# A change to a kernel

A Trainium2 kernel in raw Bass. Each change is traced through the code before it is run; then its result is given, and at the end why.

## The inputs

From the reference program:

~~~python
D_MODEL = 1024
BATCH = 1
SEQ = 512
DEPTH = 1
DEC_BATCH = 8
DEC_SEQ = 4
PAST_LEN = 256
PAGE_SIZE = 128
PLE_DIM = 256
D_FF = 2816
GLA_HEADS = 4
GLA_DK = 64
GLA_DV = 128
GLA_RANK = 16
GLA_GATE_TEMP = 16.0
GLA_CHUNK = 64
SB_HEADS = 8
SB_DH = 64
SB_QBLOCK = 128
SB_BIAS_INIT = -8.0
EPS = 1e-6
GLA_QK_W = GLA_HEADS * GLA_DK
GLA_V_W = GLA_HEADS * GLA_DV
SB_W = SB_HEADS * SB_DH
MIX_WIDTH = GLA_V_W + SB_W
IN_SIZES = (GLA_QK_W, GLA_QK_W, GLA_V_W, GLA_V_W, GLA_RANK, SB_W, SB_W, SB_W)
IN_WIDTH = 2 * GLA_QK_W + 2 * GLA_V_W + GLA_RANK + 3 * SB_W
kernel_name = 'hymba_gla_stickbreak_macaron_decoder_step'
_drawn_inputs = setup_inputs
def setup_inputs(seed: int = 0) -> dict:
    key = jax.random.key(seed)
    ks = jax.random.split(key, 40)
    n_pages = PAST_LEN // PAGE_SIZE
    used = DEC_BATCH * n_pages
    n_pool = used + used // 4
    def nrm(k, shape, scale=1.0):
        return jax.random.normal(k, shape, jnp.float32) * scale
    def gain(k, n):
        return 1.0 + nrm(k, (DEPTH, n), 0.05)
    page_table = jax.random.permutation(ks[0], n_pool)[:used].reshape(DEC_BATCH, n_pages).astype(jnp.int32)
    return {
        'x_prompt': nrm(ks[1], (BATCH, SEQ, D_MODEL)),
        'x_sample': nrm(ks[2], (DEC_BATCH, DEC_SEQ, D_MODEL)),
        'cache_sb_k': nrm(ks[3], (DEPTH, n_pool, PAGE_SIZE, SB_HEADS, SB_DH)),
        'cache_sb_v': nrm(ks[4], (DEPTH, n_pool, PAGE_SIZE, SB_HEADS, SB_DH)),
        'state_gla': nrm(ks[5], (DEPTH, DEC_BATCH, GLA_HEADS, GLA_DK, GLA_DV)),
        'page_table': page_table,
        'p_prompt': nrm(ks[6], (DEPTH, BATCH, SEQ, PLE_DIM)),
        'p_sample': nrm(ks[7], (DEPTH, DEC_BATCH, DEC_SEQ, PLE_DIM)),
        'f1_pre': gain(ks[8], D_MODEL),
        'f1_in': nrm(ks[9], (DEPTH, D_MODEL, 2 * D_FF), D_MODEL ** -0.5),
        'f1_out': nrm(ks[10], (DEPTH, D_FF, D_MODEL), D_FF ** -0.5),
        'f1_post': gain(ks[11], D_MODEL),
        'mix_pre': gain(ks[12], D_MODEL),
        'w_in': nrm(ks[13], (DEPTH, D_MODEL, IN_WIDTH), D_MODEL ** -0.5),
        'gate_w': nrm(ks[14], (DEPTH, GLA_RANK, GLA_QK_W), GLA_RANK ** -0.5),
        'gate_b': nrm(ks[15], (DEPTH, GLA_QK_W), 0.1),
        'gla_norm': gain(ks[16], GLA_DV),
        'sb_norm': gain(ks[17], SB_DH),
        'sb_bias': SB_BIAS_INIT + nrm(ks[28], (DEPTH, SB_HEADS), 0.1),
        'w_out': nrm(ks[18], (DEPTH, MIX_WIDTH, D_MODEL), MIX_WIDTH ** -0.5),
        'mix_post': gain(ks[19], D_MODEL),
        'f2_pre': gain(ks[20], D_MODEL),
        'f2_in': nrm(ks[21], (DEPTH, D_MODEL, 2 * D_FF), D_MODEL ** -0.5),
        'f2_out': nrm(ks[22], (DEPTH, D_FF, D_MODEL), D_FF ** -0.5),
        'f2_post': gain(ks[23], D_MODEL),
        'ple_pre': gain(ks[24], D_MODEL),
        'ple_w_gate': nrm(ks[25], (DEPTH, D_MODEL, D_MODEL), D_MODEL ** -0.5),
        'ple_w_up': nrm(ks[26], (DEPTH, PLE_DIM, D_MODEL), PLE_DIM ** -0.5),
        'ple_post': gain(ks[27], D_MODEL),
    }
def setup_inputs(seed=0):
    import zlib
    import numpy as np
    out = dict(_drawn_inputs(seed))
    spreads = {}
    factors = {'gla_norm': 3.476,
     'sb_bias': 8.0,
     'f2_pre': 2.957,
     'f2_post': 4.226,
     'ple_pre': 19.1,
     'ple_post': 3.482}
    for name, (base, spread) in spreads.items():
        noise = np.random.default_rng([zlib.crc32(name.encode()), seed]).standard_normal(out[name].shape)
        drawn = base * np.exp(spread * noise) if base else spread * noise
        out[name] = __import__('jax').numpy.asarray(drawn.astype(out[name].dtype))
    for name, factor in factors.items():
        out[name] = (out[name] * factor).astype(out[name].dtype)
    return out
~~~

## The kernel

This version passes the check below. Parts that the changes do not touch are left out, as marked.

~~~python
from contextlib import ExitStack
import concourse.bass as bass
from concourse import mybir
F32 = mybir.dt.float32
F32R = mybir.dt.float32r
I32 = mybir.dt.int32
U32 = mybir.dt.uint32
ALU = mybir.AluOpType
ACT = mybir.ActivationFunctionType
P = 128
D_MODEL = 1024
SEQ = 512
# ... lines 13 to 26 left out
GROUPS = (8, 8, 6)
G_FIRST = (0, 8, 16)
G_MAX = max(GROUPS)
PLAIN = 4
BLOCK = 4 * P
N_STEP = F_TILES - PLAIN
SLOT = 8 * 256
# ... lines 34 to 44 left out
class Step:
    def __init__(self, c, i=0):
        self.c, self.i = c, i
        self.n = c + 2 * i
    def parity(self, base):
        return (base + self.c) % 2
    def half(self, base):
        return (base + self.c) // 2 + self.i
def steps(eng, first, end, body):
    pairs = (end - first) // 2
    if pairs > 1:
        with eng.Fori(0, pairs) as i:
            body(Step(first, i))
            body(Step(first + 1, i))
    elif pairs:
        body(Step(first))
        body(Step(first + 1))
    if (end - first) % 2:
        body(Step(end - 1))
def plan():
    at, w, t = {}, 0, 0
    parts = []
    for name in ("f1", "f2"):
        for n, g in enumerate(GROUPS):
# ... lines 69 to 81 left out
def build(nc, a, o):
    at = plan()
    widths = []
    for name in ("f1", "f2"):
        for g in GROUPS:
# ... lines 87 to 93 left out
    with ctx:
# ... lines 95 to 101 left out
        raw = sb("raw", [P, 2, SLOT])
        with nc.sbuf_tensor("w_hi", [P, 2, SLOT], F32R) as w_hi, nc.sbuf_tensor("w_lo", [P, 2, SLOT], F32R) as w_lo:
            pass
        hold_w = sb("hold_w", [P, 2, 2, SLOT])
# ... lines 106 to 175 left out
        sb_z = [scratch(extra_flat, 0, [P, 1280]), raw[:, first_slot, 0:1280], scratch(spare[0], 0, [P, 1280]),
                scratch(extra_flat, 2560, [P, 1280]), scratch(dead, 2560, [P, 1280]), raw[:, other_slot, 0:1280],
# ... lines 178 to 225 left out
        att = [scratch(raw[:, slot, :], KD * P, [P, 8, P]) for slot in (first_slot, other_slot)]
# ... lines 227 to 253 left out
        names = """vec_in x_page_in0 x_page_in1 x_page_in2 x_page_in3 x_page_in4 x_page_in5 x_page_in6 x_page_in7 first_hi first_lo small_in first_in0 first_in1 first_in2 table_in page_in0 page_in1 page_in2 page_in3 page_in4 page_in5 page_in6 page_in7 vpage_in8 vpage_in9 vpage_in10 vpage_in11 vpage_in12 vpage_in13 vpage_in14 vpage_in15
            state_in p_in raw_in0 raw_in1 out_done masks_made pool_step
            split_hi split_lo psum_full psum_free0 psum_free1 vec_ready
            a_hi_ready a_lo_ready sq_ready sq_used rstd_ready
            sum_full sum_free upd_ready x_ready g_ready silu_ready h_raw h_hi_ready h_lo_ready
            p_hi_ready p_lo_ready
            z_full z_out z_masked abs_ready e_ready soft_log sp_ready c_full d_ready w_ready o_full o_out
            setup_new zs_full zs_out n_out
            la_full la_sum la_abs la_log la_soft_ready cum_ready
            eb_ready qe_ready kl_diff kl_exp kl_ready klt_full klt_out klb_ready last_ready
# ... lines 264 to 270 stand in the diff
        page_in = [sig[f"page_in{n}"] for n in range(8)]
        vpage_in = [sig[f"x_page_in{n}" if n < KD else f"vpage_in{n}"] for n in range(16)]
        W0 = {n: v[0] for n, v in at.items()}
        T0 = {n: v[1] for n, v in at.items()}
        SQ_BASE = {0: 0, 1: 8, 3: 15, 5: 21, 7: 28}
        SUMMED = {0: 8, 1: 7, 3: 6, 5: 7, 7: 6}
        A_BASE = [0, 8, 24, 32, 48]
        sum_quad = {0: (T0["f1_up0"] + 1) % 2, 1: (T0["f1_down2"] + KD - 1) % 2, 2: T0["in"] % 2,
                    3: T0["f2_up0"] % 2, 4: T0["f2_up0"] % 2, 5: (T0["f2_down2"] + KD - 1) % 2, 6: T0["gate"] % 2,
                    7: T0["end"] % 2}
        EDGES = {0: "in", 1: "f2_up0", 2: "gate"}
# ... lines 282 to 285 left out
        PLACED = {W0["in"] + 2: (w_extra[:, 2560:2688], w_extra[:, 2688:2816]),
                  W0["rest"]: (w_extra[:, 0:KD * P], w_extra[:, KD * P:2 * KD * P]),
                  W0["gate"] + 1: (h_flat[1][:, 0:SLOT], h_flat[1][:, SLOT:2 * SLOT]),
                  W0["gate"] + 2: slot_pair(W0["embed"]), W0["gate"] + 3: slot_pair(W0["gate"])}
        a_flat = [t_[:].rearrange("p k t -> p (k t)") for t_ in (a_hi, a_lo)]
        for name in ("f1_down2", "f2_down2"):
            for n in range(3):
                PLACED[W0[name] + 5 + n] = tuple(t_[:, 1280 * n:1280 * (n + 1)] for t_ in a_flat)
        tail_flat = b_tail[:].rearrange("p a b k t -> p (a b k t)")
        PLACED[W0["out"] + 2] = (h_flat[0][:, 4 * T:4 * T + SLOT], h_flat[1][:, 0:SLOT])
        PLACED[W0["out"] + 3] = (tail_flat[:, 0:SLOT], tail_flat[:, SLOT:2 * SLOT])
        PLACED[W0["f2_up0"] + 2] = tuple(t_[:, 4 * T:4 * T + SLOT] for t_ in h_flat)
        def placed(name, st):
            w = W0[name] + st.c
            return PLACED.get(w, slot_pair(w)) if isinstance(st.i, int) else slot_pair(w)
        def w_cols(name, first, n):
            part = W0[f"{name}_up0"] % 2
            half, c = (part + first // 4) % 2, first % 4 * BLOCK
            return w_hi[:, half, c:c + n * BLOCK], w_lo[:, half, c:c + n * BLOCK]
        def w_sums(name):
            return hold_w[:, :, W0[f"{name}_up0"] % 2, 3 * BLOCK:4 * BLOCK], sq_flat[:, 0:2 * BLOCK]
        def step_no(name, st):
            base = STEP_FIRST[name[:2]] - PLAIN + G_FIRST[int(name[-1])]
            return base + st.n
# ... lines 310 to 316 left out
        def full(eng, t, quad_free=None):
            eng.wait_ge(sig["psum_full"], t + 1)
        def ticket(st, name):
            base = T0[name]
            return base + st.n, st.parity(base), st.half(base)
        def embed_ticket(s_):
            return T0["embed"] + s_ - 1 if s_ else T0["embed_first"]
# ... lines 324 to 328 left out
        def _(sp):
            def load(w, slot, parts, wait=True):
                if wait:
                    sp.wait_ge(sig["split_lo"], w - 1)
                for dst, src in parts:
                    sp.dma_start(dst, src).then_inc(raw_in[slot], 16)
            def up(name, g0):
                def parts(st, slot):
                    src = a[f"{name}_in"][bass.ds(g0 + st.n, 1)].rearrange("a p n -> p (a n)")
                    return [(raw[:, slot, c * 1024:(c + 1) * 1024], src[:, c * 1024:(c + 1) * 1024]) for c in range(2)]
                return parts
            def down(name, g0, g):
                def parts(st, slot):
                    src = a[f"{name}_out"][bass.ds(st.n, 1)].rearrange("a p n -> p (a n)")
                    n = g * P // 2
                    return [(raw[:, slot, c * n:(c + 1) * n], src[:, g0 * P + c * n:g0 * P + (c + 1) * n]) for c in range(2)]
                return parts
            def packed(src, at_):
                def parts(st, slot):
                    v_ = src[bass.ds(at_(st), 1)].rearrange("a p n -> p (a n)")
                    return [(raw[:, slot, c * 1024:(c + 1) * 1024], v_[:, c * 1024:(c + 1) * 1024]) for c in range(2)]
                return parts
            def stage(name, n, parts, first=0):
                w0 = W0[name]
                steps(sp, first, n, lambda st: load(w0 + st.n, st.parity(w0), parts(st, st.parity(w0))))
            def pages():
# ... lines 355 to 360 left out
                full(sp, T0["rest"] + REST - 1)
# ... lines 362 to 366 left out
                def out_weight(n):
                    w = W0["out"] + n
# ... lines 369 to 393 left out
            stage("f1_up0", GROUPS[0], first, first=2)
            for name in ("f1", "f2"):
                for n, (g0, g) in enumerate(zip(G_FIRST, GROUPS)):
# ... lines 397 to 399 left out
                if name == "f1":
                    stage("in", 2, packed(a["w_in"], lambda st: st.n))
                    w = W0["in"] + 2
                    load(w, w % 2, [(raw[:, w % 2, c * 64:(c + 1) * 64], a["w_glr"][:, c * 64:(c + 1) * 64]) for c in range(2)])
                    for n in range(REST):
                        w = W0["rest"] + n
                        load(w, w % 2, [(raw[:, w % 2, c * 512:(c + 1) * 512], a["w_rest"][n][:, c * 512:(c + 1) * 512])
# ... lines 407 to 411 left out
            w = W0["embed"]
            load(w, w % 2, [(raw[:, w % 2, k * D_MODEL:(k + 1) * D_MODEL], a["ple_w_up"][:, k, :]) for k in range(2)])
# ... lines 414 to 426 left out
        def _(pe):
# ... lines 428 to 480 left out
            def edge_last(b, rhs, n_k, tiles, ready=None):
# ... lines 482 to 484 left out
                weights(W0[name] + c)
                open_ticket(t, quad, use)
                for half in range(2):
# ... lines 488 to 495 left out
                    last.then_inc(sig["psum_full" if half else "half_full"], 1)
            def edge_first(b, stage_no, sums=True):
                name = EDGES[b]
                both = [(ticket(Step(c), name), placed(name, Step(c))) for c in range(2)]
                weights(W0[name] + 1)
                for (t, quad, use), pair in both:
                    open_ticket(t, quad, use)
                for half in range(2):
                    for k in range(KD):
                        pe.wait_ge(sig["a_lo_ready"], A_BASE[stage_no] + 8 * half + k + 1)
                        for (t, quad, use), pair in both:
                            last = dense_half(quad, pair, 2, k, KD, (a_hi, a_lo), half)
                            if half and k == KD - 1:
                                last.then_inc(sig["psum_full"], 1)
# ... lines 510 to 513 left out
            def edge_second(b, width=P):
# ... lines 515 to 517 left out
                weights(W0[name] + 2)
# ... lines 519 to 527 left out
                last.then_inc(sig["psum_full"], 1)
            def product(name, n, tiles, n_k, rhs, ready=None, first=0, loop=None, end=None):
                def body(st, ready=None):
                    t, quad, use = ticket(st, name)
                    weights(W0[name] + st.n)
                    open_ticket(t, quad, use)
                    dense(quad, placed(name, st), tiles, n_k, rhs, ready).then_inc(sig["psum_full"], 1)
                if not first:
                    body(Step(0), ready)
                    first = 1
                if end is None:
                    steps(pe, first, n, body)
                    return
                steps(pe, first, loop, body)
                for c in range(loop, end):
                    body(Step(c))
            def first_up(ready):
                st = Step(0)
                t, quad, use = ticket(st, "f1_up0")
                open_ticket(t, quad, use)
                dense(quad, placed("f1_up0", st), 2, KD, A, ready).then_inc(sig["psum_full"], 1)
                st = Step(1)
                t, quad, use = ticket(st, "f1_up0")
                weights(W0["f1_up0"] + 1)
                open_ticket(t, quad, use)
                dense(quad, placed("f1_up0", st), 2, KD, A, only=0)
                first_sum()
                pe.wait_ge(sig["sum_free"], 1)
                dense(quad, placed("f1_up0", st), 2, KD, A, only=1).then_inc(sig["psum_full"], 1)
# ... lines 557 to 568 left out
            def embed(s_):
                t, slot = embed_ticket(s_), W0["embed"] % 2
                weights(W0["embed"])
# ... lines 572 to 575 left out
                for k in range(2):
                    for c in range(2):
                        for n, (wt, act) in enumerate(((w_hi, p_hi), (w_hi, p_lo), (w_lo, p_hi))):
                            for half in range(2):
                                col = k * D_MODEL + (2 * s_ + c) * P
                                last = mm(PS[:, 4 * (t % 2) + 2 * c + half, 0:HALF], wt[:, slot, col:col + P],
# ... lines 582 to 585 left out
                last.then_inc(sig["psum_full"], 1)
            def plain_end(name):
                st = Step(PLAIN - 1)
                t, quad, use = ticket(st, f"{name}_up0")
                weights(W0[f"{name}_up0"] + st.n)
                open_ticket(t, quad, use)
                dense(quad, placed(f"{name}_up0", st), 2, KD, A, gone=sig["a_gone"]).then_inc(sig["psum_full"], 1)
            def up_mixed(name, first, n):
                f = name[:2]
                def body(st, blocks=None):
                    t, quad, use = ticket(st, name)
                    m = step_no(name, st)
                    def part(slot, b, bank, start, stop):
                        if blocks is not None:
                            pe.wait_ge(sig["t_lo"], blocks + b + 1)
                        wt, act = w_cols(f, slot, 1), B_PAIR[b]
                        for k in range(4):
                            for i, (w_, a_) in enumerate(((wt[0], act[0]), (wt[0], act[1]), (wt[1], act[0]))):
                                last = mm(PS[:, 4 * quad + bank, 0:HALF], w_[:, k * P:(k + 1) * P], a_[:, k, :],
                                          start=(start and k == 0 and i == 0), stop=(stop and k == 3 and i == 2),
                                          skip_group_check=True)
                        return last
                    weights(W0[name] + st.n)
                    open_ticket(t, quad, use)
                    part(0, 0, 0, True, False).then_inc(sig["product_done"], 1)
                    part(1, 1, 2, True, True)
                    part(2, 2, 1, True, True).then_inc(sig["product_done"], 1)
                    pe.wait_ge(sig["mix_lo"], 2 * m + 1)
                    part(4, 3, 3, True, False).then_inc(sig["product_done"], 1)
                    pe.wait_ge(sig["snap_ready"], 3 * m + 1)
                    part(5, 4, 0, False, False).then_inc(sig["product_done"], 1)
                    pe.wait_ge(sig["mix_lo"], 2 * m + 2)
                    pe.wait_ge(sig["snap_ready"], 3 * m + 2)
                    part(6, 5, 3, False, True).then_inc(sig["product_done"], 1)
                    pe.wait_ge(sig["snap_ready"], 3 * m + 3)
                    part(7, 6, 0, False, True).then_inc(sig["psum_full"], 1)
                if first:
                    body(Step(first), 7 * (f == "f2"))
                    first += 1
                steps(pe, first, n, body)
            def ffn(name, b, first):
                up_mixed(f"{name}_up0", PLAIN, GROUPS[0])
                product(f"{name}_down0", KD, 1, GROUPS[0], H, h_tiles(first))
                up_mixed(f"{name}_up1", 0, GROUPS[1])
                product(f"{name}_down1", KD, 1, GROUPS[1], H, h_tiles(first + G_FIRST[1]))
                up_mixed(f"{name}_up2", 0, GROUPS[2])
                product(f"{name}_down2", KD, 1, GROUPS[2], H, h_tiles(first + G_FIRST[2]), loop=5, end=KD - 1)
                edge_last(b, H, GROUPS[2], 1)
            pe.wait_ge(sig["masks_made"], 1)
            first_up(a_tiles(0))
            product("f1_up0", PLAIN - 1, 2, KD, A, first=2)
# ... lines 637 to 640 left out
            def rest_tile(n):
# ... lines 642 to 645 left out
                dense(quad, placed("rest", st), 1, KD, A).then_inc(sig["psum_full"], 1)
# ... lines 647 to 750 left out
            def z_unit(n):
                banks_ = unit_banks(n)
                if n in (0, 1, 3):
                    t = T0["rest"] + REST - (3, 2, None, 1)[n]
# ... lines 755 to 880 left out
            def head_sum(i):
                t = T0["merge"] + i
# ... lines 883 to 899 left out
                last.then_inc(sig["psum_full"], 1)
# ... lines 901 to 908 left out
            def sample_sums():
                pe.wait_ge(psum_free[T0["merge"] % 2], T0["merge"] // 2 + 1)
# ... lines 911 to 917 left out
            for quad in range(2):
                pe.wait_ge(psum_free[quad], (T0["merge"] + 1 - quad) // 2)
# ... lines 920 to 970 left out
            pe.wait_ge(psum_free[(T0["merge"] + 2) % 2], (T0["merge"] + 2) // 2 + 1)
# ... lines 972 to 1001 left out
        def _(act):
            fn = nc.scalar.activation
            def split_into(pair, nxt, name, width):
                w0 = W0[name]
                slot = nxt.parity(w0)
                act.wait_ge(raw_in[slot], 32 * (nxt.half(w0) + slot))
                fn(pair[0][:, 0:width], raw[:, slot, 0:width], ACT.Copy).then_inc(sig["split_hi"], 1)
            def split(st, name, t):
                nxt = Step(st.c + 1, st.i)
                if t is not None:
                    act.wait_ge(sig["psum_full"], t)
                split_into(slot_pair(W0[name] + nxt.c), nxt, name, widths[W0[name] + nxt.c])
            def split_edge(name, c, t):
                st = Step(c)
                act.wait_ge(sig["psum_full"], t)
                split_into(placed(name, st), st, name, widths[W0[name] + c])
# ... lines 1018 to 1075 left out
            def stage(name, n, body, first=0, end=None, follow=None):
                def one(st):
                    t, quad, use = ticket(st, name)
                    split(st, name, t)
                    body(st, t, quad, use)
# ... lines 1081 to 1083 left out
                if end is None:
                    steps(act, first, n - 1, one)
                    if follow is None:
                        one(Step(n - 1))
                    else:
                        t, quad, use = ticket(Step(n - 1), name)
                        act.wait_ge(sig["psum_full"], t)
                        mix_front(follow, Step(0))
                        mix_begin(follow, Step(0))
                        body(Step(n - 1), t, quad, use)
                else:
                    steps(act, first, end, one)
            def up(name):
                def body(st, t, quad, use):
                    up_gate(name, st)
                    up_high(name, st)
                return body
# ... lines 1101 to 1104 left out
            def up_high(name, st):
                n = up_base[name] + st.n
                act.wait_ge(sig["h_raw"], n + 1)
                fn(h_hi[:, bass.ds(st.n, 1), :].rearrange("p a t -> p (a t)"), flat(us),
                   ACT.Copy).then_inc(sig["h_hi_ready"], 1)
            def mix_front(name, st):
                w0, slot = W0[name], st.parity(W0[name])
# ... lines 1112 to 1118 stand in the diff
                    dst = dst.rearrange("p (a n) -> p a n", a=2)
                fn(dst, src, ACT.Copy).then_inc(sig["mix_hi"], 1)
            def snap(name, st, n):
                t, quad, use = ticket(st, name)
                act.wait_ge(sig["product_done"], 5 * step_no(name, st) + (1, 3, 4)[n])
                dst = (s_row[:, 0:HALF], s45, s_row[:, HALF:T])[n]
                src = PS[:, 4 * quad + 1:4 * quad + 4:2, 0:HALF] if n == 1 else PS[:, 4 * quad, 0:HALF]
                fn(dst, src, ACT.Copy).then_inc(sig["snap_ready"], 1)
            def mix_begin(name, st):
                act.wait_ge(sig["psum_full"], ticket(st, name)[0])
                mix_high(name, st, 0)
            def block_high(f, n):
                act.wait_ge(*((sig["b_made"], 8 * f + 8) if n < 2 else (sig["t_made"], 4 * f + 4)))
                fn(B_PAIR[n][0], B_RAW[n], ACT.Copy).then_inc(sig["t_hi"], 1)
            def plain_end(name):
                f, up0, st, first = int(name == "f2"), f"{name}_up0", Step(PLAIN - 1), Step(PLAIN)
                act.wait_ge(sig["psum_full"], ticket(st, up0)[0])
                mix_front(up0, first)
                for n in range(3, 6):
                    act.wait_ge(sig["a_gone"], 3 * f + n - 2)
# ... lines 1139 to 1145 left out
            def up_mixed(name, first, n):
                def body(st, last=False, begun=False):
                    if not begun:
                        snap(name, st, 0)
                    act.wait_ge(sig["product_done"], 5 * step_no(name, st) + 2)
                    nxt = Step(st.c + 1, st.i)
                    if last:
                        split(st, name, None)
                    else:
                        mix_front(name, nxt)
                    snap(name, st, 1)
                    snap(name, st, 2)
                    if not last:
                        mix_high(name, nxt, 0)
                    up_gate(name, st)
                    if not last:
                        act.wait_ge(sig["psum_full"], ticket(nxt, name)[0])
                        mix_high(name, nxt, 1)
                    up_high(name, st)
                if first:
                    body(Step(first), begun=True)
# ... lines 1167 to 1169 left out
                steps(act, first, n - 1, body)
                body(Step(n - 1), last=True)
# ... lines 1172 to 1176 left out
            def down1(j):
                def body(st, t, quad, use):
                    act.wait_ge(psum_free[quad], use + 1)
                    n = SQ_BASE[j] + st.n
                    act.wait_ge(sig["sq_used"], n - 1)
                    fn(sq[:, st.parity(0), :], y[:, bass.ds(st.n, 1)].rearrange("p k a t -> p (k a t)"),
                       ACT.Square).then_inc(sig["sq_ready"], 1)
                return body
            def ffn(name, b, after):
                j = 2 * b + 1
                up_mixed(f"{name}_up0", PLAIN, GROUPS[0])
                stage(f"{name}_down0", KD, down0, follow=f"{name}_up1")
                up_mixed(f"{name}_up1", 0, GROUPS[1])
                stage(f"{name}_down1", KD, lambda st, t, quad, use: None, follow=f"{name}_up2")
                up_mixed(f"{name}_up2", 0, GROUPS[2])
# ... lines 1192 to 1206 left out
            for c0, c1, landed in FIRST:
                act.dma_start(raw[:, 0, c0:c1], a["f1_in"][0][:, c0:c1]).then_inc(landed, 16)
            act.wait_ge(sig["vec_in"], 16)
            for k in range(KD):
# ... lines 1211 to 1213 left out
                if k < 3:
                    c0, c1, landed = FIRST[k]
                    act.wait_ge(landed, 16)
                    fn(w_hi[:, 0, c0:c1], raw[:, 0, c0:c1], ACT.Copy).then_inc(sig["first_hi" if k < 2 else "split_hi"], 1)
                fn(flat(y[:, k]), flat(x[:, k]), ACT.Square).then_inc(sig["sq_ready"], 1)
                if k == 5:
                    split(Step(0), "f1_up0", None)
            norm(0)
            nc.scalar.preload_act_table(ACT.Silu)
            up("f1_up0")(Step(0), *ticket(Step(0), "f1_up0"))
            stage("f1_up0", GROUPS[0], up("f1_up0"), first=1, end=2)
            for n in range(2):
                block_high(0, n)
            stage("f1_up0", GROUPS[0], up("f1_up0"), first=2, end=3)
# ... lines 1228 to 1284 left out
            for n in range(REST):
                if n + 1 < REST:
                    split(Step(n), "rest", T0["rest"] + n)
# ... lines 1288 to 1305 left out
                elif n == 18:
                    for t in (T0["rest"] + 6, T0["rest"] + 7):
# ... lines 1308 to 1331 left out
            def head_square(i):
                if i >= 2:
                    full(act, T0["merge"] + i - 2)
# ... lines 1335 to 1338 left out
            def head_log(i):
                t = T0["merge"] + i
# ... lines 1341 to 1350 left out
            def head_root(i):
                t = T0["merge"] + i
# ... lines 1353 to 1362 left out
            for h in range(SB_HEADS):
# ... lines 1364 to 1375 left out
                if h == 5:
                    act.wait_ge(sig["psum_full"], T0["merge"])
                    split(Step(-1), "out", None)
# ... lines 1379 to 1415 left out
            split_edge("out", 1, T0["merge"])
            split_edge("out", 2, T0["merge"])
# ... lines 1418 to 1424 left out
            for n in range(3):
# ... lines 1426 to 1428 left out
                else:
                    split_edge("f2_up0", n - 1, t)
                out_body(Step(n), t, quad, use)
            split_edge("f2_up0", 2, T0["out"] + 3)
            edge(1, "f2_pre")
            norm(4, 1)
            split_edge("f2_up0", 3, T0["f2_up0"] + 2)
            nc.scalar.preload_act_table(ACT.Silu)
            for c in range(3):
                up("f2_up0")(Step(c), *ticket(Step(c), "f2_up0"))
# ... lines 1439 to 1447 left out
            def between(half, k):
                if half == 0 and k in (1, 3):
                    e_tiles(k // 2)
                if half == 0 and k == 4:
                    split_edge("gate", 1, T0["f2_down2"] + KD)
                    e_tiles(2)
                    e_tiles(3)
                if half and k == 2:
                    split_edge("gate", 2, T0["embed"] + 3)
# ... lines 1457 to 1459 left out
            for n in range(3):
                t, quad, use = ticket(Step(n), "gate")
                if n == 1:
                    split_edge("gate", 3, T0["gate"] + 2)
# ... lines 1464 to 1481 left out
        def _(dve):
            v = nc.vector
            def split_into(pair, nxt, name, width):
                w0 = W0[name]
                slot = nxt.parity(w0)
                dve.wait_ge(sig["split_hi"], w0 + nxt.n + 1)
                v.tensor_tensor(pair[1][:, 0:width], raw[:, slot, 0:width], pair[0][:, 0:width].bitcast(F32),
                                ALU.subtract).then_inc(sig["split_lo"], 1)
            def split(st, name):
                nxt = Step(st.c + 1, st.i)
                split_into(slot_pair(W0[name] + nxt.c), nxt, name, widths[W0[name] + nxt.c])
            def split_edge(name, c):
                st = Step(c)
                split_into(placed(name, st), st, name, widths[W0[name] + c])
# ... lines 1496 to 1504 left out
            def edge_x(b, half, k):
                n, tok = 16 * b + 8 * half + k, slice(half * HALF, (half + 1) * HALF)
                dve.wait_ge(sig["upd_ready"], n + 1)
                v.tensor_tensor(x[:, k, half, :], work[:, k % 2, tok], x[:, k, half, :], ALU.add).then_inc(sig["x_ready"], 1)
# ... lines 1509 to 1513 left out
            def edge_add(b, half, k):
# ... lines 1515 to 1519 left out
                ins = v.tensor_tensor(sum_sq[:, tok], y[:, 0, half, :] if k == 1 else sum_sq[:, tok], y[:, k, half, :],
                                      ALU.add)
# ... lines 1522 to 1547 left out
            def stage(name, n, body, first=0, end=None, follow=None):
                def one(st):
                    t, quad, use = ticket(st, name)
                    split(st, name)
                    body(st, t, quad, use)
# ... lines 1553 to 1555 left out
                if end is None:
                    steps(dve, first, n - 1, one)
                    if follow is None:
                        one(Step(n - 1))
                    else:
                        mix_front(follow, Step(0))
                        mix_low(follow, Step(0), 0)
                        body(Step(n - 1), *ticket(Step(n - 1), name))
                else:
                    steps(dve, first, end, one)
            def up(name, j):
                def body(st, t, quad, use):
                    out_of(name, j, st, t, quad, use)
                    dve.wait_ge(psum_free[quad], use + 1)
                    dve.wait_ge(sig["silu_ready"], up_base[name] + st.n + 1)
                    v.tensor_tensor(us, us, gs, ALU.mult).then_inc(sig["h_raw"], 1)
                    up_low(name, st)
                return body
# ... lines 1574 to 1578 left out
                v.tensor_tensor(us, banks(quad, 2, 2), r, ALU.mult).then_inc(psum_free[quad], 1)
            def up_low(name, st):
                dve.wait_ge(sig["h_hi_ready"], up_base[name] + st.n + 1)
                hs = bass.ds(st.n, 1)
                v.tensor_tensor(h_lo[:, hs, :].rearrange("p a t -> p (a t)"), flat(us),
                                h_hi[:, hs, :].bitcast(F32).rearrange("p a t -> p (a t)"),
                                ALU.subtract).then_inc(sig["h_lo_ready"], 1)
# ... lines 1586 to 1604 stand in the diff
                hi, lo = w_cols(name[:2], 4 + 2 * n, 2)
                hi = hi.bitcast(F32)
                if n == 0:
                    hi, lo = [t_.rearrange("p (a n) -> p a n", a=2) for t_ in (hi, lo)]
                v.tensor_tensor(lo, w_sums(name[:2])[n], hi, ALU.subtract).then_inc(sig["mix_lo"], 1)
            def up_mixed(name, first, n):
                def body(st, last=False):
                    t, quad, use = ticket(st, name)
                    m, h, nxt = step_no(name, st), up_base[name] + st.n, Step(st.c + 1, st.i)
                    if last:
                        split(st, name)
                    else:
                        mix_front(name, nxt)
                    dve.wait_ge(sig["product_done"], 5 * m + 5)
                    dve.wait_ge(sig["snap_ready"], 3 * m + 3)
                    v.tensor_tensor(gs, s_row.rearrange("p (a t) -> p a t", a=2), banks(quad, 2, 2),
                                    ALU.add).then_inc(sig["g_ready"], 1)
                    if not last:
                        mix_low(name, nxt, 0)
                    full(dve, t)
                    dve.wait_ge(sig["h_lo_ready"], h)
                    v.tensor_tensor(us, PS[:, 4 * quad:4 * quad + 1, 0:HALF].broadcast_to([P, 2, HALF]), s45,
                                    ALU.add).then_inc(psum_free[quad], 1)
                    dve.wait_ge(psum_free[quad], use + 1)
                    dve.wait_ge(sig["silu_ready"], h + 1)
                    v.scalar_tensor_tensor(us, us, -1.0, gs, ALU.mult, ALU.mult).then_inc(sig["h_raw"], 1)
                    if not last:
                        mix_low(name, nxt, 1)
                    up_low(name, st)
                if first:
                    body(Step(first))
# ... lines 1636 to 1638 left out
                steps(dve, first, n - 1, body)
                body(Step(n - 1), last=True)
            def block_values(f):
                for k in range(KD):
                    c = VEC[f"f{f + 1}_pre"] + k
                    v.scalar_tensor_tensor(flat(y[:, k]), flat(x[:, k]), vec[:, c:c + 1], flat(rstd[:, 0]), ALU.mult,
                                           ALU.mult).then_inc(sig["b_made"], 1)
            def block_low(f, n):
                dve.wait_ge(sig["t_hi"], 7 * f + n + 1)
                v.tensor_tensor(B_PAIR[n][1], B_RAW[n], B_PAIR[n][0].bitcast(F32), ALU.subtract).then_inc(sig["t_lo"], 1)
            def block_differences(f):
                b11, b12, b22 = b_part[11], b_part[12], b_part[22]
                v.tensor_tensor(b11, b11, b12, ALU.subtract).then_inc(sig["t_made"], 1)
                dve.wait_ge(sig["t_made"], 4 * f + 1)
                v.tensor_tensor(b12, b22, b12, ALU.subtract).then_inc(sig["t_made"], 1)
            def block_sums(f):
                b21 = b_part[21]
                dve.wait_ge(sig["t_made"], 4 * f + 2)
                v.scalar_tensor_tensor(t2_raw, b_part[11], -1.0, b_part[22], ALU.mult,
                                       ALU.subtract).then_inc(sig["t_made"], 1)
                dve.wait_ge(sig["t_made"], 4 * f + 3)
                v.scalar_tensor_tensor(b21, t2_raw, -1.0, b21, ALU.mult, ALU.subtract).then_inc(sig["t_made"], 1)
            def plain_end(name, j):
                f, up0, st, first = int(name == "f2"), f"{name}_up0", Step(PLAIN - 1), Step(PLAIN)
# ... lines 1663 to 1674 left out
            def down1(st, t, quad, use):
                full(dve, t)
                yt = y[:, bass.ds(st.n, 1)].rearrange("p k a t -> p (k a) t")
                v.tensor_tensor(yt, banks(quad, 0, 2), yt, ALU.add).then_inc(psum_free[quad], 1)
# ... lines 1679 to 1684 left out
            def down_half(b):
                name, c = LAST[b]
                t, quad, use = ticket(Step(c), name)
                def out(half):
# ... lines 1689 to 1693 left out
                    v.tensor_tensor(yt, half_bank(quad, 0, half), yt, ALU.add).then_inc(
# ... lines 1695 to 1706 left out
            def ffn(name, b, after):
                up_mixed(f"{name}_up0", PLAIN, GROUPS[0])
                stage(f"{name}_down0", KD, lambda st, t, quad, use: None, follow=f"{name}_up1")
                up_mixed(f"{name}_up1", 0, GROUPS[1])
                stage(f"{name}_down1", KD, down1, follow=f"{name}_up2")
                up_mixed(f"{name}_up2", 0, GROUPS[2])
# ... lines 1713 to 1728 left out
            for k in range(KD):
                input_tile(k, "f1_pre")
                if k < 3:
                    c0, c1, _ = FIRST[k]
                    dve.wait_ge(sig["first_hi" if k < 2 else "split_hi"], k + 1 if k < 2 else 1)
                    v.tensor_tensor(w_lo[:, 0, c0:c1], raw[:, 0, c0:c1], w_hi[:, 0, c0:c1].bitcast(F32),
                                    ALU.subtract).then_inc(sig["first_lo" if k < 2 else "split_lo"], 1)
            split(Step(0), "f1_up0")
            for k in range(1, KD):
# ... lines 1738 to 1740 left out
                v.tensor_tensor(sum_sq[:], flat(y[:, 0]) if k == 1 else sum_sq[:], flat(y[:, k]), ALU.add).then_inc(
                    sig["sq_used"], 2 if k == 1 else 1)
            dve.wait_ge(sig["rstd_ready"], 1)
            up("f1_up0", 0)(Step(0), *ticket(Step(0), "f1_up0"))
            block_values(0)
            stage("f1_up0", GROUPS[0], up("f1_up0", 0), first=1, end=2)
# ... lines 1747 to 1749 left out
            stage("f1_up0", GROUPS[0], up("f1_up0", 0), first=2, end=3)
# ... lines 1751 to 1776 left out
            def log_decays():
                for p in range(2):
                    dve.wait_ge(sig["la_full"], p + 1)
                    v.tensor_scalar(la_raw[p].rearrange("p (a t) -> p a t", a=2), PS[:, 2 + 4 * p:4 + 4 * p, 0:HALF],
                                    vec[:, 64 + p:65 + p], None, ALU.add).then_inc(sig["la_sum"], 1)
                    dve.wait_ge(sig["la_sum"], p + 1)
                    v.scalar_tensor_tensor(la_soft[p], la_raw[p], -1.0, la_raw[p], ALU.mult, ALU.max).then_inc(sig["la_abs"], 1)
                for p in range(2):
# ... lines 1785 to 1788 left out
                    for c in range(N_CH):
                        tok = slice(c * P, (c + 1) * P)
                        v.tensor_tensor_scan(cum[:, p, tok], ones[:], la_raw[p][:, tok], 0.0, ALU.mult, ALU.add)
                    v.tensor_tensor_scan(cum[:, p, SEQ:T], scan_keep[:], la_raw[p][:, SEQ:T], 0.0, ALU.mult,
                                         ALU.add).then_inc(sig["cum_ready"], 1)
# ... lines 1794 to 1864 left out
            def chunk_states(p):
# ... lines 1866 to 1868 left out
                for c in range(1, N_CH):
                    dve.wait_ge(sig["state_ready"], N_CH * p + c)
                    v.scalar_tensor_tensor(state[p][:, c, :], state[p][:, c - 1, :], decay_last[:, p, c:c + 1],
                                           PS[:, 7, c * P:(c + 1) * P], ALU.mult, ALU.add).then_inc(sig["state_ready"], 1)
            def sample_states(p, part):
                dve.wait_ge(sig["sn_full"], 4 * p + part + 1)
                dve.wait_ge(sig["sn_decayed"], p + 1)
                for hh in range(2):
# ... lines 1877 to 1879 left out
                    ins = v.tensor_tensor(st_, src, st_, ALU.add)
# ... lines 1881 to 1888 left out
            for n in range(REST):
                if n + 1 < REST:
                    split(Step(n), "rest")
# ... lines 1892 to 1937 left out
            def softplus(n, z_, s_):
                dve.wait_ge(sig["soft_log"], n + 1)
                v.scalar_tensor_tensor(s_, z_, 0.0, s_, ALU.max, ALU.add).then_inc(sig["sp_ready"], 1)
# ... lines 1941 to 1966 left out
            def sample_logits():
                dve.wait_ge(sig["setup_new"], 2)
                dve.wait_ge(sig["z_full"], TURN + 1)
                v.scalar_tensor_tensor(z_past.rearrange("p (a n) -> p a n", a=2),
                                       PS[:, unit_banks(TURN)[0], :].rearrange("p (a n) -> p a n", a=2), SB_DH ** -0.5,
                                       cols.unsqueeze(1).broadcast_to([P, 2, 256]), ALU.mult,
                                       ALU.add).then_inc(sig["zs_out"], 1)
                dve.wait_ge(sig["zs_full"], 1)
                v.scalar_tensor_tensor(z_new, PS[new, 7, 0:256], SB_DH ** -0.5, cols[new, :], ALU.mult,
                                       ALU.add).then_inc(sig["zs_out"], 1)
                dve.wait_ge(sig["zs_out"], 2)
                v.tensor_tensor(z_new, z_new, neg_cols.rearrange("p g k n -> p (g k n)"), ALU.add).then_inc(sig["z_masked"], 1)
# ... lines 1979 to 1981 left out
            def out_low(c):
                w = W0["out"]
                dve.wait_ge(sig["split_hi"], w + 1)
                cols_ = slice(c * SLOT // 2, (c + 1) * SLOT // 2)
                ins = v.tensor_tensor(w_lo[:, w % 2, cols_], raw[:, w % 2, cols_], w_hi[:, w % 2, cols_].bitcast(F32),
# ... lines 1987 to 2070 left out
            for c in range(3):
                split_edge("f2_up0", c)
            edge(1, "mix_post", "f2_pre", 3, mix_half)
            n, t, quad, use = F_TILES, *ticket(Step(0), "f2_up0")
# ... lines 2075 to 2088 left out
            split_edge("f2_up0", 3)
# ... lines 2090 to 2092 left out
            up("f2_up0", 4)(Step(1), *ticket(Step(1), "f2_up0"))
# ... lines 2094 to 2096 left out
            up("f2_up0", 4)(Step(2), *ticket(Step(2), "f2_up0"))
# ... lines 2098 to 2150 left out
            for half in range(2):
                dve.wait_ge(sig["rstd_ready"], 2 * 7 + half)
                for k in range(KD + 1):
# ... lines 2154 to 2160 left out
                    if k:
                        dve.wait_ge(sig["upd_ready"], n)
                        xt = x[:, k - 1, half, :]
                        v.tensor_tensor(xt, final[(k - 1) % 2], xt, ALU.add).then_inc(sig["x_ready"], 1)
# ... lines 2165 to 2169 left out
        def _(pool):
# ... lines 2171 to 2190 left out
            def add_square(j, k):
# ... lines 2192 to 2196 left out
                else:
                    pool.wait_ge(sig["sq_used"], n)
                    g.tensor_tensor(sum_sq[:], sum_sq[:], sq[:, k % 2, :], ALU.add).then_inc(sig["sq_used"], 1)
# ... lines 2200 to 2215 left out
            then(g.tensor_tensor(nn, level_mask[0:N_SAMPLE, 0, 0:N_SAMPLE], level_mask[0:N_SAMPLE, 1, 0:N_SAMPLE], ALU.add))
            then(g.tensor_scalar(nn, nn, -MASKED, MASKED, ALU.mult, ALU.add))
# ... lines 2218 to 2223 left out
            then(g.tensor_tensor(head_mask[:], row_head[:, 0], row_head[:, 1], ALU.add))
            then(g.tensor_tensor(head_mask[:], head_mask[:], row_head[:, 2], ALU.add))
            then(g.tensor_tensor(head_mask[:], head_mask[:], row_head[:, 3], ALU.add))
            picks = ident[:].rearrange("p (b h t) -> p b h t", b=4, h=SB_HEADS)
            then(g.tensor_tensor(row_pick[:], picks[:, :, 0], picks[:, :, 1], ALU.add))
            for h in range(2, SB_HEADS):
                then(g.tensor_tensor(row_pick[:], row_pick[:], picks[:, :, h], ALU.add))
# ... lines 2231 to 2236 stand in the diff
            old = a["state_gla"][0].rearrange("b (p h) d v -> p (h d) b v", p=2)
            new_out = o[6][0].rearrange("b (p h) d v -> p (h d) b v", p=2)
            state_out = o[4][0, 0].rearrange("(p h) d v -> p (h d) v", p=2)
            for p in range(2):
                pool.dma_start(state_old[p], old[p]).then_inc(sig["state_in"], 16)
            full(pool, T0["in"] + 1)
            for n in (1, 0):
# ... lines 2244 to 2266 left out
            for t in (T0["rest"] + 14, T0["rest"] + 15):
                pool.wait_ge(psum_free[t % 2], t // 2 + 1)
            pool.dma_start(o[2], proj[:, SK:SK + 4].rearrange("p k a t -> p k (a t)")).then_inc(sig["k_stored"], 16)
            t = T0["rest"] + REST - 1
# ... lines 2271 to 2297 left out
            for p in range(4):
                then(g.tensor_copy(bias_cols[:, :, p].rearrange("p g (h n) -> p g h n", h=2),
                                   bias[:, 2 * p:2 * p + 2].unsqueeze(1).unsqueeze(3).broadcast_to([P, 2, 2, 4 * DEC_SEQ])))
            pool.sem_inc(sig["setup_new"], 1)
            pool.wait_ge(sig["nat_out"], N_CH)
            pool.dma_start(o[3][0, 0].rearrange("(c p) h d -> p c (h d)", p=P), v_nat[:]).then_inc(sig["v_stored"], 16)
            pool.dma_start(o[5][0].rearrange("b t h d -> (b t) (h d)"), new_nat[:, 1, :]).then_inc(sig["nat_stored"], 16)
# ... lines 2305 to 2312 stand in the diff
         (1, DEC_BATCH, DEC_SEQ, SB_HEADS, SB_DH), (1, DEC_BATCH, GLA_HEADS, GLA_DK, GLA_DV)]
def kernel(**inputs):
    import numpy as np
    import concourse.bacc as bacc
    from concourse.bass_utils import run_bass_kernel_spmd
    i = {n: np.asarray(v) for n, v in inputs.items()}
    def columns(prompt, sample):
# ... lines 2320 to 2326 left out
    for f in ("f1", "f2"):
        tiles = i[f"{f}_in"][0].reshape(KD, P, 2, F_TILES, P)
        blocks_ = tiles.reshape(2, 4, P, 2, F_TILES, P).transpose(4, 2, 3, 0, 1, 5).reshape(F_TILES, P, 4, BLOCK)
        data[f"{f}_in"] = np.concatenate([tiles[:, :, :, :PLAIN].transpose(3, 1, 0, 2, 4).reshape(PLAIN, P, SLOT),
                                          blocks_[PLAIN:, :, (0, 1, 3, 2)].reshape(-1, P, SLOT)])
# ... lines 2332 to 2363 left out
~~~

## The check

Each version is built for the chip and then run in the instruction-level simulator with its race detector on. The run must end, and the outputs must be finite and agree with the reference within bounds. A version can fail by a data race, a semaphore race, a deadlock, NaN or inf, wrong values, a read of memory that it has not written, or a refusal by the build. The simulator fills memory that was never written with NaN and refuses most reads of bytes that still belong to an earlier tile.

## Change 1, to the kernel above

~~~diff
--- before.py
+++ after.py
@@ -264,7 +264,7 @@
             lev_diff lev_exp lev_q lev_k lev_full att_out u_full state_ready
             og_full og_out wide_out on_full on_out sn_full sn_decayed sn_out
             gv_full gv_out so_out q_zero diag_half qz_ready k_stored v_stored nat_stored state_stored new_stored m_mid pg_ready pg_sig pg_out gg_ready m_sq m_norm m_ready sp_high_ready sp_low_ready sum_r_made nat_full nat_out ms_sq ms_sum ms_free ms_norm ms_ready half_full half_free y_half edge_sq pre_sq pre_add pre_ready pg_half
-            product_done snap_ready w_added mix_hi mix_lo b_made t_made t_hi t_lo a_gone""".split()
+            product_done snap_ready w_added w_paired mix_hi mix_lo b_made t_made t_hi t_lo a_gone""".split()
         sig = {n: sem(n) for n in names}
         raw_in = [sig["raw_in0"], sig["raw_in1"]]
         psum_free = [sig["psum_free0"], sig["psum_free1"]]
@@ -1112,7 +1112,9 @@
                 act.wait_ge(raw_in[slot], 32 * (st.half(w0) + slot))
                 fn(w_cols(name[:2], 0, 3)[0], raw[:, slot, 0:3 * BLOCK], ACT.Copy).then_inc(sig["split_hi"], 1)
             def mix_high(name, st, n):
-                act.wait_ge(sig["w_added"], 4 * step_no(name, st) + 3 + n)
+                act.wait_ge(sig["w_added"], 2 * step_no(name, st) + 1 + n)
+                if n:
+                    act.wait_ge(sig["w_paired"], 2 * step_no(name, st) + 2)
                 src = w_sums(name[:2])[n]
                 dst = w_cols(name[:2], 4 + 2 * n, 2)[0]
                 if n == 0:
@@ -1586,19 +1588,16 @@
             def mix_front(name, st):
                 w0, slot, m = W0[name], st.parity(W0[name]), step_no(name, st)
                 dve.wait_ge(raw_in[slot], 32 * (st.half(w0) + slot))
-                w11, w12, w22, w21 = [raw[:, slot, n * BLOCK:(n + 1) * BLOCK] for n in range(4)]
+                w11, w12 = [raw[:, slot, n * BLOCK:(n + 1) * BLOCK] for n in range(2)]
                 (first, later) = w_sums(name[:2])
-                s1, s2, s4, s3 = first[:, 0], first[:, 1], later[:, 0:BLOCK], later[:, BLOCK:2 * BLOCK]
-                if not isinstance(m, int) or m:
-                    dve.wait_ge(sig["mix_lo"], 2 * m)
-                v.tensor_tensor(s1, w21, w22, ALU.add).then_inc(sig["w_added"], 1)
-                v.tensor_tensor(s3, w11, w21, ALU.add).then_inc(sig["w_added"], 1)
-                dve.wait_ge(sig["w_added"], 4 * m + 1)
+                s1, s2, s4 = first[:, 0], first[:, 1], later[:, 0:BLOCK]
+                dve.wait_ge(sig["w_paired"], 2 * m + 1)
                 v.tensor_tensor(s2, s1, w11, ALU.add).then_inc(sig["w_added"], 1)
-                dve.wait_ge(sig["w_added"], 4 * m + 3)
+                dve.wait_ge(sig["w_added"], 2 * m + 1)
                 v.tensor_tensor(s4, s2, w12, ALU.add).then_inc(sig["w_added"], 1)
                 hi, lo = w_cols(name[:2], 0, 3)
                 dve.wait_ge(sig["split_hi"], w0 + st.n + 1)
+                dve.wait_ge(sig["w_paired"], 2 * m + 2)
                 v.tensor_tensor(lo, raw[:, slot, 0:3 * BLOCK], hi.bitcast(F32), ALU.subtract).then_inc(sig["split_lo"], 1)
             def mix_low(name, st, n):
                 dve.wait_ge(sig["mix_hi"], 2 * step_no(name, st) + n + 1)
@@ -2231,6 +2230,21 @@
             then(g.memset(scan_keep[:], 1.0))
             then(g.memset(scan_keep[:, 0:N_SAMPLE:DEC_SEQ], 0.0))
             pool.sem_inc(sig["masks_made"], 1)
+            def mix_pairs(name, first, n):
+                def body(st):
+                    w0, slot, m = W0[name], st.parity(W0[name]), step_no(name, st)
+                    pool.wait_ge(raw_in[slot], 32 * (st.half(w0) + slot))
+                    w11, w22, w21 = [raw[:, slot, b * BLOCK:(b + 1) * BLOCK] for b in (0, 2, 3)]
+                    (early, later) = w_sums(name[:2])
+                    if not isinstance(m, int) or m:
+                        pool.wait_ge(sig["mix_lo"], 2 * m)
+                    g.tensor_tensor(early[:, 0], w21, w22, ALU.add).then_inc(sig["w_paired"], 1)
+                    g.tensor_tensor(later[:, BLOCK:2 * BLOCK], w11, w21, ALU.add).then_inc(sig["w_paired"], 1)
+                body(Step(first))
+                steps(pool, first + 1, n, body)
+            mix_pairs("f1_up0", PLAIN, GROUPS[0])
+            mix_pairs("f1_up1", 0, GROUPS[1])
+            mix_pairs("f1_up2", 0, GROUPS[2])
             for k in range(SUMMED[1]):
                 add_square(1, k)
             pool.wait_ge(sig["sum_full"], 5)
@@ -2305,8 +2319,11 @@
             pool.wait_ge(sig["state_stored"], 16 * 2)
             for j in (3, 5, 7):
                 if j == 5:
+                    mix_pairs("f2_up0", PLAIN, GROUPS[0])
                     pool.wait_ge(sig["t_lo"], 7 + 5)
                     pool.dma_start(p_raw, a["p"]).then_inc(sig["p_in"], 16)
+                    mix_pairs("f2_up1", 0, GROUPS[1])
+                    mix_pairs("f2_up2", 0, GROUPS[2])
                 for k in range(SUMMED[j]):
                     add_square(j, k)
 _OUTS = [(P, KD, T), None, (P, 4, T), (1, 1, SEQ, SB_HEADS, SB_DH), (1, 1, GLA_HEADS, GLA_DK, GLA_DV),
~~~

### Trace

1. Hunks in order.
 - Names: one new semaphore, `w_paired`.
 - ACT `mix_high`: the `w_added` threshold goes from 4m+3+n to 2m+1+n, and for n=1 a wait on `w_paired` 2m+2 is added. It reads `w_sums`.
 - DVE `mix_front`: loses the adds s1 and s3 and the `mix_lo` 2m wait. It gains waits on `w_paired` 2m+1 and 2m+2, and `w_added` now counts two per step.
 - Pool, after `masks_made`: new `mix_pairs` for f1_up0 (tiles 4–7), f1_up1 and f1_up2. It reads `raw` and writes both sum buffers.
 - Pool, at j == 5: the same for f2, around the `p_raw` load.

2. Counts. Per step m, Pool increments `w_paired` twice (s1, then s3) and DVE increments `w_added` twice (s2, then s4).
 - At m=0, DVE waits `w_paired` 1 and makes s2, waits `w_added` 1 and makes s4. ACT `mix_high` 0 waits `w_added` 1, `mix_high` 1 waits `w_added` 2 and `w_paired` 2.
 - At m=9 the values are 19 and 20 for both. At m=17 they are 35 and 36.
 - f2 starts at `step_no` 18 if `STEP_FIRST` is N_STEP; that table is in an omitted part, but `mix_lo` uses the same numbering. `w_paired` has one incrementing engine, so no different increment can meet a wait early. The counts agree.

3. Loops. Pool runs `body(Step(4))`, then `steps(pool, 5, 8)`: one pair, so tiles 5 and 6 unrolled, then 7. For up1: Step(0), then a `Fori` of three pairs for tiles 1–6, then 7. For up2 (6 tiles): 0, pairs 1–4, then 5. Totals are 4+8+6=18 steps, matching N_STEP. Inside the loop `m` is not an int, so the `mix_lo` wait is issued.

4. Can `raw` be refilled under Pool's reads? SP's `load` waits `sig["split_lo"], w - 1`, the split of the slot's previous weight. DVE's final subtraction, which increments `split_lo`, now first does `dve.wait_ge(sig["w_paired"], 2 * m + 2)`. Both Pool reads of `raw` are therefore complete before the slot is released. That wait closes it.

5. Are the sums overwritten while step m-1 still reads them? Pool waits `mix_lo` 2m, so both `mix_low` operations of m-1 have completed. Each waited on its `mix_hi`, so ACT's reads are also done; `mix_high` waited on `w_added`, so s2 and s4 had completed too. From the second mixed step on, this recycling is ordered.

6. What protects the buffers at m=0, where `if not isinstance(m, int) or m:` skips the wait? First, what are those bytes?
 - `w_hi` and `w_lo` are allocated in a `with` whose body is `pass`, and `hold_w` `[P, 2, 2, SLOT]` follows. Its size equals both tensors together, and its use fits an F32 alias of them: index 0 hi/lo, then half, then column.
 - `w_sums` takes `hold_w[:, :, W0[f"{name}_up0"] % 2, 3 * BLOCK:4 * BLOCK]`. `w_cols` puts slots 0–2 in that half and 4–7 in the other, leaving exactly slot 3 for these sums.
 - With W0["f1_up0"] = 0, s1 is `w_hi[:, 0, 1536:2048]`.

7. Who else uses `w_hi[:, 0, 1536:2048]` beforehand? The plain tiles, at SLOT = 8·256 = 2048 columns each. Tile 0 visibly fills `w_hi[:, 0, ...]`; the slot alternates by weight, so tile 2 (w=2) also lies in half 0. PE reads it in `product("f1_up0", PLAIN - 1, 2, KD, A, first=2)`, two output tiles over eight k, 16 blocks of 128 columns, so all 2048 columns, including 1536:2048.

8. When may Pool write there for m=0? Its only wait is `pool.wait_ge(raw_in[slot], 32 * (st.half(w0) + slot))` with slot 0 and half (0+4)//2 = 2, so 64. That is weights 2 and 4 at two DMAs of 16 each, the first tile being loaded by ACT under other semaphores.
 - The load of w=4 waits `split_lo` ≥ 3.
 - `split_lo` reaches 3 when w=2 has been split: DVE's stage step 1 does that, behind ACT's split, which waits `psum_full` T0+1, only tile 0 finished.
 - So w=4 may arrive while PE is on tile 1 or 2. No wait in this chain names tile 2's matmuls. PE itself may start tile 2 only once w=2 is split, the same event that frees SP to fetch w=4.

9. Does something earlier on Pool supply the order? Pool signals `masks_made` just before `mix_pairs`, and PE waits for that signal before `first_up`. The ordering runs from Pool to PE, not back. The printed lines between contain no `psum_full` or `psum_free` wait, and nothing before `masks_made` can depend on tile 2, since PE has not begun.

10. How was this ordered before? s1 was a DVE add in `mix_front`, called after the stage that ends at tile 2. The `up` body runs `out_of` on PE's banks, so DVE had consumed tile 2. ACT's `mix_front` likewise follows `act.wait_ge(sig["psum_full"], ticket(st, up0)[0])`, which with ticket 3 means tiles 0–2 are finished. Moving the add to Pool left that implied order behind. The PSUM and TensorE queues give Pool no order; engines synchronise only by semaphores, as the Trainium skill (Trainium Architecture — The Big Picture) states.

11. Size of the window. Tile 2 takes 2·8·3·2 = 96 matmuls of up to HALF columns, after tile 1's equal batch and the norm sum. One 1 MiB load (128·2048·4) follows the same `split_lo` event. Arrival before tile 2 ends is likely, not a remote case. Pool then writes w21+w22 over weights PE is still reading: an unordered write and read of SBUF, and, if values were compared, wrong ones too.

12. Remaining places.
 - s3 goes to `sq_flat[:, 0:1024]`. For f1, the printed early squares go to `y`, so no conflict shows; other aliases of sq are in omitted lines.
 - For f2, m=18, `mix_lo` 36 is already met, so Pool is again held by `raw_in` alone. The load of tile 4 follows the split of tile 2, which `PLACED` puts in `h_flat`, while tile 0 still sits in the ordinary slot. PE's `edge_first` on tile 0 comes much later than that split (`split_edge("f2_up0", 2, ...)` precedes `edge(1, ...)`). The same fault appears there, unless omitted Pool lines hold it.
 - Up1 and up2: down weights are 1024 or 768 columns wide, so they do not reach column 1536. Those are clean.
 - Legality: F32 SBUF operands on Pool `tensor_tensor`, no PSUM. Legal.
 - Deadlock: Pool's f1 steps need only SP loads and earlier mix steps, and `add_square(1, ...)` is first needed in f1_down2, after those steps, so no cycle shows. `p_raw` is merely loaded later, well before the embed.

13. Weighing. Counts, `raw` reuse and steady-state sums hold. The first fault met is Pool's first write of s1 into `w_hi` half 0, unordered against PE's reads of plain tile 2. A race detector should report it before values are compared; wrong values would rank second. The forecast is a data race.

Verdict before the run: it fails with a data race (chance of passing: 6 in 100).

### Result

The version failed with a data race.

~~~text
RaceCondition: Single-core race (core 0)
READ(w_hi) without proper synchronization with prior op WRITE(hold_w) which is Pool instruction #58, but this READ is only synchronized with Pool instructions through #9.
Prior Instruction I-12228 :  PL TensorTensor wait:S[raw_in0]>=64 out=[dt.float32@hold_w_set+1536:[[8192, 128], [1, 512]]] in=[dt.float32@raw_set+1536:[[4096, 128], [1, 512]], dt.float32@raw_set+1024:[[4096, 128], [1, 512]]] op=AluOpType.add  update:S[w_paired]++1
Current Instruction I-1218 :  PE Matmult out=[dt.float32@PS_set:[[4096, 128], [1, 272]]] in=[dt.float32r@a_hi_set+3264:[[4352, 128], [1, 272]], dt.float32r@w_hi_set+1536:[[4096, 128], [1, 128]]] start_tensor_calc=False stop_tensor_calc=False tile_size=(128, 128) tile_position=(0, 0) 
~~~

## Trying a fix

Step 8 found it: Pool #58 waits only for `raw_in0` 64 before writing `hold_w`+1536, while PE's `w_hi`+1536 read knows Pool only through #9. Pool must wait for plain tile 2's `psum_full`; placed in `mix_pairs`, that also covers f2 (step 12).

~~~diff
--- before.py
+++ after.py
@@ -2241,4 +2241,6 @@
                     g.tensor_tensor(early[:, 0], w21, w22, ALU.add).then_inc(sig["w_paired"], 1)
                     g.tensor_tensor(later[:, BLOCK:2 * BLOCK], w11, w21, ALU.add).then_inc(sig["w_paired"], 1)
+                if first:
+                    full(pool, T0[name] + PLAIN - 2)
                 body(Step(first))
                 steps(pool, first + 1, n, body)
~~~

Only the two `up0` calls have a nonzero `first`, and there Pool now waits for `psum_full` T0+3, so tiles 0 to 2 are read before s1 lands. Tile 3 sits in the other half. Those tiles need nothing that Pool does later, so no cycle shows, and no count moves. What remains is a hidden conflict: s3 reaches `sq_flat` earlier than DVE wrote it, and an alias in a left-out line could object. Chance of passing: 83 in 100.

The patched version passed the check.

The run passed, so the message's race is gone and no second fault showed, at f2's call or at s3 in `sq_flat`; the patched version was not run on a chip. The patch cures the fault by a semaphore wait and keeps the adds on Pool. It gives up starting m=0 while tiles 1 and 2 run and m=18 while tiles 0 to 2 run; s3 waits too, and by the printed placements s1 of f2 would need only tile 0 finished.

## Why change 1 failed

The deciding rule is that engines are ordered only by semaphores, which the Trainium skill gives in Trainium Architecture — The Big Picture. In the kernel before the change the s1 add was on DVE, behind the stage that ends at tile 2. `psum_full` ≥ T0+3 states that order for Pool, since matmuls complete in program order. Nothing else orders the two, so a chip too could run the add before tile 2's read, as the message lists them, and PE would then multiply by the sum in place of tile 2's weights.

The trace in hindsight. Step 8 decided it, with steps 6 and 7 supplying the aliasing. The result settles the inference in step 6 that `hold_w` overlays `w_hi`, which rested on an empty `with` body.

Two details do not hold. Step 9 says that PE waits for the `masks_made` signal given just before `mix_pairs`; the message has PE synchronized with Pool only through instruction #9, while the add is #58, so PE's wait of 1 is probably met by an earlier signal in lines left out. Step 9's ground "since PE has not begun" then falls too, but its conclusion, that nothing orders Pool behind PE's tile 2, stands. Step 12 gives s3 the whole of `sq_flat[:, 0:1024]`; s3 fills only columns 512 to 1023, and s4 has the first 512.

Step 10 leaned on DVE lines that are partly left out. Step 12's second fault, f2's Pool sum over tile 0, was not reported by the failing run, which names f1's add; the patched version has the same wait there, so no run shows whether f2 alone would have failed.

To carry over. When work moves to another engine, list what its old place in program order implied about the bytes it reads and writes, aliases included, and find a semaphore wait, or a chain of them, that states it on the new engine, above all for the first trip where a reuse wait is skipped.
